# A change to a kernel

A Trainium2 kernel in raw Bass. Each change is traced through the code before it is run; then its result is given, and at the end why.

## The inputs

From the reference program:

~~~python
D_MODEL = 1024
BATCH = 1
SEQ = 256
DEPTH = 4
CHUNK = 64
N_MIXERS = 3
HEAD_DIM = 64
N_HEADS = D_MODEL // HEAD_DIM
D_FF = -(-8 * D_MODEL // (3 * 256)) * 256
RMS_EPS = 1e-6
ROPE_THETA = 10000.0
RW_DECAY_LORA = max(32, int(round(1.8 * D_MODEL ** 0.5 / 32)) * 32)
RW_AAA_LORA = max(32, int(round(1.8 * D_MODEL ** 0.5 / 32)) * 32)
RW_MV_LORA = max(32, int(round(1.3 * D_MODEL ** 0.5 / 32)) * 32)
RW_GATE_LORA = max(32, int(round(0.6 * D_MODEL ** 0.8 / 32)) * 32)
RW_GN_EPS = HEAD_DIM * 1e-5
SB_QBLOCK = 128
DS_TOPK_MAX = 256
DS_IDX_HEADS = 8
DS_IDX_DIM = 64
DS_QBLOCK = CHUNK
DS_IN_WIDTH = 3 * D_MODEL + DS_IDX_HEADS * DS_IDX_DIM + DS_IDX_DIM + DS_IDX_HEADS
N_RWKV = (DEPTH + 2) // 3
N_SB = (DEPTH + 1) // 3
N_DSA = DEPTH // 3
DEPTH_2 = 2
GRID_W = 64
CTX_LEN = 256
EPS = 1e-6
N_MOD = 9
D_FF_2 = 2816
CONV_A_W = 256
CONV_A_K = 3
SGU_W = 256
SGU_GROUPS = 4
SGU_GROUP_W = SGU_W // SGU_GROUPS
CHUNK_2 = 128
DA_HEADS = 4
DA_HEAD_DIM = 64
CONF_W = 256
def setup_inputs(seed=0):
    out = dict(first_inputs(seed))
    for name, value in second_inputs(seed + 1).items():
        if name != "x":
            out[name + "_2"] = value
    return out
def setup_inputs(seed=0):
    import zlib
    import numpy as np
    out = dict(_drawn_inputs(seed))
    spreads = {}
    factors = {'norm_mix': 3.098,
     'norm_ffn': 3.861,
     'rw_w1': 8.0,
     'rw_w2': 8.0,
     'rw_a0': 3.478,
     'rw_v0': 8.0,
     'rw_v1': 3.573,
     'rw_v2': 3.525,
     'rw_k_k': 5.325,
     'rw_k_a': 3.224,
     'rw_ln_w': 7.197,
     'rw_ln_b': 7.513,
     'ds_q_norm': 8.0,
     'ds_k_norm': 8.0,
     'norm_g_2': 4.588,
     'sgu_b_2': 56.1,
     'lam_p_2': 3.077,
     'subln_g_2': 200.0,
     'conf_db_2': 64.0,
     'conf_ln_g_2': 200.0,
     'conf_ln_b_2': 200.0,
     'final_g_2': 23.686}
    for name, (base, spread) in spreads.items():
        noise = np.random.default_rng([zlib.crc32(name.encode()), seed]).standard_normal(out[name].shape)
        drawn = base * np.exp(spread * noise) if base else spread * noise
        out[name] = jnp.asarray(drawn.astype(out[name].dtype))
    for name, factor in factors.items():
        out[name] = (out[name] * factor).astype(out[name].dtype)
    return out
~~~

## The kernel

This version passes the check below. Parts that the changes do not touch are left out, as marked.

~~~python
from contextlib import ExitStack, contextmanager
import numpy as np
import concourse.bass as bass
import concourse.mybir as mybir
F32 = mybir.dt.float32
F32R = mybir.dt.float32r
ACT = mybir.ActivationFunctionType
ALU = mybir.AluOpType
AX_X = mybir.AxisListType.X
P = 128
S = 256
TT = S // P
D = 1024
C = D // P
H = 16
DH = 64
# ... lines 17 to 19 left out
CHUNK = 64
NCH = S // CHUNK
L_W, L_A, L_G, L_V = 64, 64, 160, 32
IDX_H = 8
TOPK = S // 4
EPS = 1e-6
GN_EPS = DH * 1e-5
DECAY = float(np.exp(np.float64(-0.5)))
NEG = -3.0e38
TAKEN = -3.2e38
HIDE = -1.0e30
RING = 4
KPAN = 8
D2 = 2
N_MOD = 9
# ... lines 35 to 38 left out
CF_W, CF_K = 256, 31
# ... lines 40 to 51 left out
        self.seen = {}
# ... lines 53 to 56 left out
        self.seen[sem, name_of(eng)] = value
    def after(self, eng, sem, n=1):
        have = self.at(eng, sem) + n
        self.start(eng, sem, have)
        if (sem, name_of(eng)) in self.turns:
            i, per = self.turns[sem, name_of(eng)]
            assert have > 0
            return i * per + have
        return have if have > 0 else None
# ... lines 66 to 72 left out
        for sem, k in per.items():
# ... lines 74 to 77 left out
    def __init__(self, name, steps, panels, tokens_out=False, direct=False, by_chunk=False):
        self.name, self.steps, self.panels = name, steps, panels
# ... lines 80 to 84 left out
        self.tiles = TT if tokens_out else 1 + max(p[4] for p in panels)
# ... lines 86 to 88 left out
def dense(name, w, col, n_out, operand, kc=C, tokens_out=False):
    deep, width = (KPAN * P // S, S) if tokens_out else (KPAN, P)
    groups = [(k0, min(deep, kc - k0)) for k0 in range(0, kc, deep)]
    return Projection(name, n_out // width, [(w, col, k0, nk, 0, operand) for k0, nk in groups], tokens_out)
def by_chunk(name, w, operand):
    return Projection(name, C, [(w, 0, 0, 1, 0, operand)], by_chunk=True)
# ... lines 95 to 163 left out
def build(nc, a, out, CONST_AT):
# ... lines 165 to 171 left out
    with ExitStack() as ctx:
# ... lines 173 to 179 left out
        def sem(name):
            return ctx.enter_context(nc.semaphore(name))
        def v3(t, n=S):
            return t[:, :].rearrange("p (c t) -> p c t", t=n)
# ... lines 184 to 198 left out
        VEC3 = sb("VEC3", 12)
        ones = sb("ones", P)
        eps = sb("eps", 3)
# ... lines 202 to 207 left out
        W = []
# ... lines 209 to 213 left out
        OUTH = sb("OUTH", C * S, F32R, at=w_at[7])
        OUTL = sb("OUTL", C * S, F32R, at=w_at[8])
        SQSUM, SQLAST = (sb(f"sq{k}", S, at=w_at[5] + (C // 2 + k) * S * 4) for k in range(2))
# ... lines 217 to 224 left out
        bank = [ctx.enter_context(nc.psum_tensor(f"bank{i}", [P, 512], F32)) for i in range(8)]
        def const(name):
            o, n = CONST_AT[name]
            return cst[:, o:o + n]
# ... lines 229 to 234 left out
        after, repeat = counts.after, counts.repeat
# ... lines 236 to 261 left out
        bank_free = sem("bank_free")
        operand_ready = sem("operand_ready")
# ... lines 264 to 277 left out
        dve_step = sem("dve_step")
        act_step = sem("act_step")
        out_landed = sem("out_landed")
        head_in = sem("head_in")
        head_sums = sem("head_sums")
        head_taken = sem("head_taken")
        root_ready = sem("root_ready")
# ... lines 285 to 315 left out
        later_ready = sem("later_ready")
        logit_ready = sem("logit_ready")
        att_ready = sem("att_ready")
        heads_out = sem("heads_out")
# ... lines 320 to 325 stand in the diff
        small_landed = sem("small_landed")
        small_ready = sem("small_ready")
        h_ready = sem("h_ready")
        hi_part = sem("hi_part")
# ... lines 330 to 360 left out
        A = (AH_v[:, :, 0:S], AL_v)
        A_SHIFTED = (AH_v[:, :, 0:S + 2], AL_v)
        OUT = (v3(OUTH), v3(OUTL))
        HID = (v3(HH), v3(HL))
        BR = (v3(BRH), v3(BRL))
        G = {}
        order = []
        def plan(g):
            g.p0 = sum(x.n_panels for x in order)
            g.t0 = sum(x.n_tiles for x in order)
            order.append(g)
            G[g.name] = g
        def entire(name, w, operand):
            return dense(name, w, 0, D, operand)
        def plan_ffn(name, w_gate, gate_col, w_up, up_col, w_down, operand=A):
            plan(pair(f"{name}.up", w_gate, gate_col, C, w_up, up_col, C, F, operand, operand))
            plan(dense(f"{name}.down", w_down, 0, D, HID, kc=FC))
        for layer in range(DEPTH):
            if layer % 3 == 0:
                for j, n in enumerate("rkv"):
                    plan((by_chunk if n == "r" else entire)(f"rw{layer}.{n}", a["rw_w_rkv"][layer // 3, j], A))
                plan(Projection(f"ada{layer // 3}", ADA_GROUPS * RING // ADA_SETS,
                                [(a["w_ada_2"][layer // 3], 0, 0, C, 0, None)], direct=True))
                plan(dense(f"rw{layer}.out", a["rw_w_out"][layer // 3], 0, D, OUT))
            elif layer % 3 == 1:
                for j, n in enumerate("qkv"):
# ... lines 387 to 394 stand in the diff
            plan_ffn(f"ffn{layer}", a["ffn_w_gu"][layer], 0, a["ffn_w_gu"][layer], F, a["ffn_w_down"][layer])
        BRANCH = {"a": (0, CA_W), "b": (2, SG_W), "c": (4, DA_W), "d": (8, CF_W)}
        MERGE_ORDER = "abdc"
        FULL = [(0, "c"), (0, "x"), (1, "x")]
        def plan_mix(l, s):
            w = a["w_in_2"][l]
            pre = f"mix{l}{s}"
            if (l, s) not in FULL:
                plan(dense(f"{pre}.k", w, K_OFF, DA_W, OUT))
                plan(dense(f"{pre}.v", w, V_OFF, DA_W, OUT, tokens_out=True))
                return
            plan(dense(f"{pre}.d", w, D_OFF, 2 * CF_W, A))
            plan(dense(f"{pre}.ab", w, A_OFF, Q_OFF - A_OFF, A))
            plan(dense(f"{pre}.k", w, K_OFF, DA_W, A))
# ... lines 409 to 427 left out
        SUMS_AT, ROOT_AT, FILL_AT = {}, {}, {}
# ... lines 429 to 453 left out
        def load_panel(sp, g, s, slot, k=0):
            w, col, k0, nk, _, _ = g.panels[k]
            if g.by_chunk:
                sp.dma_start(raw[slot][:, 0:D], w[bass.ds(s * P, P), :]).then_inc(raw_landed[slot], 16)
# ... lines 458 to 468 left out
        def sp_direct(sp, name):
# ... lines 470 to 473 left out
            for rnd in range(ADA_GROUPS):
                if rnd == 1:
                    sp.wait_ge(panels_done, before)
                for j in range(RING):
# ... lines 478 to 482 left out
                    dst, landed = ada_slot(rnd, j)
# ... lines 484 to 502 left out
        def pool_panels(pool, name):
            g = G[name]
            def step(s, j):
                for k, (_, _, _, nk, _, _) in enumerate(g.panels):
# ... lines 507 to 509 left out
                    pool.tensor_tensor(wlo[slot][:, 0:n], raw[slot][:, 0:n], whi[slot][:, 0:n],
                                                   ALU.subtract).then_inc(lo_ready, 1)
# ... lines 512 to 516 left out
        def act_panels(act, name, work=None, by_hand=False, then=None):
            g = G[name]
            x_next, own = NORM_AFTER.get(name, (None, False))
            split_for = SPLIT_AFTER.get(name)
            at = order.index(g)
            following = order[at + 1] if at + 1 < len(order) else None
            def step(s, j):
                for k in range(g.pps):
                    act.wait_ge(panels_done, after(act, panels_done))
                    if work:
                        work(s, j, k)
                    q = j * g.pps + k + RING
                    if isinstance(s, int) and s * g.pps + k + RING >= g.n_panels:
                        if following and not following.direct:
                            act_round(act, following, s * g.pps + k + RING - g.n_panels)
                    else:
                        act_round(act, g, q)
                    if then:
                        then(s, j, k)
                if isinstance(s, int):
                    act_prepare(act, name, s)
                if split_for:
                    if s > 0:
                        act.wait_ge(bank_free, g.t0 + s)
                    act_high_parts(act, split_for, chunks_until(FFN[split_for].after_own, s))
                if x_next is not None and isinstance(s, int):
                    if own and s > squared[0]:
                        act.wait_ge(bank_free, g.t0 + s)
                    act_squares(act, x_next, s if own else min(C, squared[0] + 2))
            if by_hand:
                return lambda s: step(s, s % g.body)
            n = g.body * g.pps
            per = {panels_done: n, **{r: 16 * n // RING for r in raw_landed}}
            if work:
                per |= work.per
            if then:
                per |= then.per
            steps_of(act, g, per, step, peel=then is not None, last_straight=True)
        HALF_H, RSTD_BANK = (bank[5][:, 0:S], bank[6][:, 0:S]), bank[7][:, 0:S]
        def act_prepare(act, host, s):
# ... lines 557 to 572 left out
            if (host, s) in FILL_AT:
                name, chunks = FILL_AT[host, s]
# ... lines 575 to 581 left out
        def dve_prepare(dve, host, s):
# ... lines 583 to 589 left out
            if (host, s) in FILL_AT:
                name, chunks = FILL_AT[host, s]
# ... lines 592 to 609 left out
        squared = [0]
        high_made, low_made = [0], [0]
        SCALED, SQUARE = bank[5][:, 0:S], bank[5][:, S:2 * S]
        def chunks_until(own, s):
            return s if own or s == 0 else s + 1
        def act_high_parts(act, name, until):
            f = FFN[name]
            for c in range(high_made[0], until):
# ... lines 618 to 622 left out
                if f.gain is None:
                    dst, made = (SQLAST[:, :], last_square) if c == C - 1 else (SQUARE, hi_part)
# ... lines 625 to 676 left out
        def pe_panels(pe, name, fills=1, by_hand=False, chunked=False, chunk_ready=operand_ready, after_first=None):
# ... lines 678 to 685 left out
            def tokens_step(s, j):
                for k, (_, _, k0, nk, _, (oh, ol)) in enumerate(g.panels):
                    slot = (g.p0 + j * g.pps + k) % RING
                    pe.wait_ge(lo_ready, after(pe, lo_ready))
                    for tt in range(TT):
                        if k == 0:
                            free_bank()
                        ps = bank[(g.t0 + j * g.tiles + tt) % RING][:, 0:g.width]
# ... lines 694 to 700 left out
            def step(s, j):
# ... lines 702 to 704 left out
                for k, (_, _, k0, nk, tile, (oh, ol)) in enumerate(g.panels):
                    slot = (g.p0 + j * g.pps + k) % RING
                    ps = bank[(g.t0 + j * g.tiles + tile) % RING]
# ... lines 708 to 727 left out
        def pe_first_tiles(pe, name, n):
# ... lines 729 to 732 left out
            for c in range(C):
                pe.wait_ge(operand_ready, after(pe, operand_ready))
                for s in range(n):
                    slot = (g.p0 + s) % RING
                    ps = bank[(g.t0 + s) % RING][:, 0:S]
# ... lines 738 to 742 left out
        def dve_tiles(dve, name, take, per=None, by_hand=False):
            g = G[name]
            def step(s, j):
                dve.wait_ge(panels_done, after(dve, panels_done, g.pps))
                take(s, j, [bank[(g.t0 + j * g.tiles + t) % RING] for t in range(g.tiles)])
            if by_hand:
                return lambda s: step(s, s % g.body)
            steps_of(dve, g, {panels_done: g.body * g.pps, **{k: v * g.body for k, v in (per or {}).items()}}, step)
            dve.wait_ge(bank_free, tiles_of(name))
        def take_copy(dve, dst, scale=None):
            def take(s, j, banks):
                o = dst[:, bass.ds(s * S, S)]
                if scale is None:
                    dve.tensor_copy(o, banks[0][:, 0:S]).then_inc(bank_free, 1)
                else:
                    dve.tensor_scalar(o, banks[0][:, 0:S], scale, None, ALU.mult).then_inc(bank_free, 1)
            return take
        def take_tokens(dve, dst):
            def take(s, j, banks):
                for tt in range(TT):
                    dve.tensor_copy(dst[:, tt, bass.ds(s * S, S)], banks[tt][:, 0:S]).then_inc(bank_free, 1)
            return take
        def take_residual(dve, x, gate=None):
            def take(s, j, banks):
                o = x[:, bass.ds(s * S, S)]
                if gate is None:
                    dve.tensor_tensor(o, o, banks[0][:, 0:S], ALU.add).then_inc(bank_free, 1)
                else:
                    dve.scalar_tensor_tensor(o, banks[0][:, 0:S], gate[:, bass.ds(s, 1)], o,
                                                          ALU.mult, ALU.add).then_inc(bank_free, 1)
            return take
        def split(dve, src, dst=None):
            hi, lo = dst or A
            n = src.shape[1] // S
            src = src[:, :].rearrange("p (c t) -> p c t", t=S)
            dve.tensor_copy(hi[:, 0:n], src).then_inc(dve_step, 1)
            dve.wait_ge(dve_step, after(dve, dve_step))
            dve.tensor_tensor(lo[:, 0:n], src, hi[:, 0:n], ALU.subtract).then_inc(operand_ready, 1)
            dve.wait_ge(operand_ready, after(dve, operand_ready))
# ... lines 782 to 800 left out
        def dve_norm(dve, x, gain, h, shift=None, to_operand=True):
# ... lines 802 to 827 left out
        def tiles_of(name):
            return G[name].t0 + G[name].n_tiles
# ... lines 830 to 880 left out
        def pe_ffn_down(pe, name, by_hand=False):
# ... lines 882 to 884 left out
            def take(s, j, banks):
                dve.wait_ge(silu_ready, after(dve, silu_ready))
                o = bass.ds(s * S, S)
                dve.tensor_tensor(hidden, silu[j % 2][:, :], banks[1][:, 0:S], ALU.mult).then_inc(bank_free, 2)
                dve.wait_ge(bank_free, after(dve, bank_free, 2))
                dve.tensor_copy(HH[:, o], hidden).then_inc(dve_step, 1)
                dve.wait_ge(dve_step, after(dve, dve_step))
                dve.tensor_tensor(HL[:, o], hidden, HH[:, o], ALU.subtract).then_inc(hidden_ready, 1)
                dve.wait_ge(hidden_ready, after(dve, hidden_ready))
# ... lines 894 to 935 left out
        def pe_heads(pe, mat, src, chunks=C, first=4, ready=head_in):
            pe.wait_ge(ready, after(pe, ready))
            for c in range(chunks):
                mm = pe.matmul(bank[first + c // 2][:, (c % 2) * S:(c % 2 + 1) * S], mat, src[:, c * S:(c + 1) * S],
                               start=True, stop=True)
                if c % 2 or c == chunks - 1:
                    mm.then_inc(head_sums, 1)
        def dve_heads(dve, take, chunks=C, first=4):
            for c in range(0, chunks, 2):
                dve.wait_ge(head_sums, after(dve, head_sums))
                n = min(2, chunks - c) * S
                op = take(slice(c * S, c * S + n), bank[first + c // 2][:, 0:n])
            return op
        def act_inverse_root(act, t):
            act.activation(t, t, ACT.Ln).then_inc(act_step, 1)
            act.wait_ge(act_step, after(act, act_step))
            act.activation(t, t, ACT.Exp, scale=-0.5).then_inc(root_ready, 1)
        offset = sb("offset", 4)
        LAM = sb("LAM", 8)
        RW_H, RW_D, RW_XA, RW_XB, RW_R, RW_K, RW_A, RW_CUM, RW_G = W[0], W[1], W[2], CTX, W[3], W[4], W[6], W[7], W[8]
# ... lines 956 to 1355 left out
        def pe_rwkv(pe, layer):
# ... lines 1357 to 1387 left out
            for p in range(4):
                if p % 2 == 0:
                    pe.wait_ge(head_in, after(pe, head_in))
                for c in range(2):
                    cs = slice((2 * p + c) * S, (2 * p + c + 1) * S)
                    mm = pe.matmul(CENTRED[p][:, c * S:(c + 1) * S], CENTRE[:, :], RW_Y[:, cs], start=True, stop=True)
                mm.then_inc(centred, 1)
            for p in range(4):
                pe.wait_ge(centre_squares, after(pe, centre_squares))
                for c in range(2):
                    cs = slice((2 * p + c) * S, (2 * p + c + 1) * S)
# ... lines 1399 to 1405 left out
        def dve_scan(dve, layer):
# ... lines 1407 to 1414 left out
            for ch in range(NCH):
# ... lines 1416 to 1428 left out
                for lv in range(1, 6):
# ... lines 1430 to 1437 left out
                    if ch == 0 and lv < 5:
                        if lv == 1:
                            dve.wait_ge(lora_taken, after(dve, lora_taken, 8))
                        for c in (2 * lv - 2, 2 * lv - 1):
                            cs = slice(c * S, (c + 1) * S)
# ... lines 1443 to 1448 left out
                        dve.scalar_tensor_tensor(CENTRE[:, :], const("headones"), -1.0 / DH, const("ident"),
                                                 ALU.mult, ALU.add).then_inc(centre_made, 1)
                for k, h in enumerate(HALF):
                    dve.wait_ge(chunk_out, after(dve, chunk_out))
                    cs = slice(k * C // 2, (k + 1) * C // 2)
# ... lines 1454 to 1467 left out
        def dve_rwkv(dve, layer):
# ... lines 1469 to 1471 left out
            def mixed(k, dst):
                for c in range(C):
                    cs = slice(c * S, (c + 1) * S)
# ... lines 1475 to 1508 left out
            for c in range(C):
                cs = slice(c * S, (c + 1) * S)
# ... lines 1511 to 1525 left out
            for c in range(C):
                cs = slice(c * S, (c + 1) * S)
# ... lines 1528 to 1578 left out
        HS = TT * S
        def slots(t, n=4):
            return [t[:, k * HS:(k + 1) * HS] for k in range(n)]
        SB_AT = [sum(S - j * P for j in range(st)) for st in range(TT + 1)]
        SB_N = SB_AT[TT]
# ... lines 1584 to 1588 left out
        SB_BANK = (4, 5, 2, 3)
        def head_rows(hd):
            return slice(DH * (hd % 2), DH * (hd % 2) + DH), hd // 2
        def pe_sb(pe):
# ... lines 1593 to 1614 left out
            def output(hd):
                r, c = head_rows(hd)
                pe.wait_ge(att_ready, after(pe, att_ready))
                if hd % 2 == 0 and hd >= 4:
                    pe.wait_ge(heads_taken, after(pe, heads_taken))
# ... lines 1620 to 1643 left out
            pe.wait_ge(heads_taken, after(pe, heads_taken, 2))
            pe_panels(pe, "sb.out")
        def act_sb(act):
# ... lines 1647 to 1650 left out
            def softplus(pair_):
                for hd in pair_:
                    act.wait_ge(z_ready, after(act, z_ready))
                    act.activation(SB_SP[hd % 4], bank[SB_BANK[hd % 4]][:, 0:SB_N], ACT.Abs).then_inc(act_step, 1)
                for hd in pair_:
                    act.wait_ge(act_step, after(act, act_step))
                    act.activation(SB_SP[hd % 4], SB_SP[hd % 4], ACT.Exp, scale=-1.0).then_inc(act_step, 1)
                for hd in pair_:
                    act.wait_ge(act_step, after(act, act_step))
                    act.activation(SB_SP[hd % 4], SB_SP[hd % 4], ACT.Ln, bias=1.0).then_inc(exps_ready, 1)
            softplus(pairs[0])
            for g, pair_ in enumerate(pairs):
                if g + 1 < len(pairs):
                    softplus(pairs[g + 1])
                for hd in pair_:
                    act.wait_ge(logit_ready, after(act, logit_ready))
                    act.activation(SB_LOG[hd % 8], SB_LOG[hd % 8], ACT.Exp).then_inc(att_raw, 1)
# ... lines 1668 to 1670 left out
        def dve_sb(dve, layer):
# ... lines 1672 to 1675 left out
            def masked(hd):
                b = hd % 4
                dve.wait_ge(exps_ready, after(dve, exps_ready))
                ps = bank[SB_BANK[b]][:, 0:SB_N]
                dve.scalar_tensor_tensor(SB_SP[b], ps, 0.0, SB_SP[b], ALU.max, ALU.add).then_inc(dve_step, 1)
                dve.wait_ge(dve_step, after(dve, dve_step))
                dve.tensor_tensor(SB_MASKED[b], SB_SP[b], const("earlier"), ALU.mult).then_inc(later_in, 1)
                dve.tensor_tensor(SB_LOG[hd % 8], ps, SB_SP[b], ALU.subtract).then_inc(dve_step, 1)
                dve.wait_ge(dve_step, after(dve, dve_step))
                dve.wait_ge(later_in, after(dve, later_in))
            def logits(hd):
                dve.wait_ge(later_ready, after(dve, later_ready))
                o = SB_LOG[hd % 8]
                dve.tensor_tensor(o, o, bank[6 + hd % 2][:, 0:SB_N], ALU.subtract).then_inc(logit_ready, 1)
            def weights(hd):
                dve.wait_ge(att_raw, after(dve, att_raw))
                o = SB_LOG[hd % 8]
                dve.tensor_tensor(o, o, const("earlier"), ALU.mult).then_inc(att_ready, 1)
            def store(pair_):
                dve.wait_ge(heads_out, after(dve, heads_out))
                c = pair_[0] // 2
                dve.tensor_copy(O_[:, c * S:(c + 1) * S], bank[c % 2][:, 0:S]).then_inc(heads_taken, 1)
# ... lines 1698 to 1710 left out
            store(pairs[-1])
            dve.wait_ge(logit_ready, after(dve, logit_ready, H))
            dve.wait_ge(att_ready, after(dve, att_ready, H))
# ... lines 1714 to 1728 stand in the diff
        def sp_ds_small(sp):
            w = a["ds_w_in"][0]
            for k in range(2):
                sp.dma_start(
                    kiw[:, :].rearrange("p (c m) -> p c m", m=P)[:, :, k * DH:(k + 1) * DH],
                    w[:, DS_COLS:DS_COLS + DH].rearrange("(c p) m -> p c m", p=P)).then_inc(small_landed, 16)
            sp.dma_start(wiw[:, :].rearrange("p (c m) -> p c m", m=IDX_H),
# ... lines 1736 to 1742 stand in the diff
                               start=c == 0, stop=c == C - 1)
            mm.then_inc(small_ready, 1)
            for tt in range(TT):
                for c in range(C):
# ... lines 1747 to 1781 stand in the diff
                if hd >= 2:
                    pe.wait_ge(logit_ready, after(pe, logit_ready))
                for qt in range(TT):
                    mm = pe.matmul(bank[4 + hd % 2][:, qt * S:(qt + 1) * S], DS_Q[r, c * S + qt * P:c * S + (qt + 1) * P],
                                   DS_K[r, c * S:(c + 1) * S], start=True, stop=True)
                mm.then_inc(ds_z_ready, 1)
            def turn(hd):
                pe.wait_ge(att_ready, after(pe, att_ready))
                for qt in range(TT):
                    for st in range(TT):
                        mm = pe.transpose(bank[6 + hd % 2][:, st * S + qt * P:st * S + (qt + 1) * P],
                                          DS_L[hd % 4][:, qt * S + st * P:qt * S + (st + 1) * P], const("ident"))
                mm.then_inc(att_turned, 1)
            def output(hd):
                r, c = head_rows(hd)
                pe.wait_ge(att_turned_taken, after(pe, att_turned_taken))
                if hd % 2 == 0 and hd >= 4:
                    pe.wait_ge(heads_taken, after(pe, heads_taken))
                for st in range(TT):
                    mm = pe.matmul(bank[c % 2][r, 0:S], DS_V[:, st * D + hd * DH:st * D + (hd + 1) * DH],
# ... lines 1802 to 1808 left out
                turn(hd)
                if hd:
                    output(hd - 1)
# ... lines 1812 to 1843 stand in the diff
                for qt in range(TT):
                    l = DS_L[b][:, qt * S:(qt + 1) * S]
                    op = act.activation(l, l, ACT.Exp, bias=top[:, 4 * b + qt:4 * b + qt + 1],
# ... lines 1847 to 1857 left out
                if hd + 2 < H:
                    powers(hd + 2)
            act.wait_ge(heads_out, after(act, heads_out, 2))
# ... lines 1861 to 1955 stand in the diff
                if hd >= 4:
                    dve.wait_ge(att_turned, after(dve, att_turned))
                l = DS_L[b]
                dve.scalar_tensor_tensor(l, bank[4 + hd % 2][:, :], DH ** -0.5, SEL, ALU.mult, ALU.add).then_inc(dve_step, 1)
# ... lines 1960 to 1965 left out
            def weights(hd):
# ... lines 1967 to 1971 left out
                for qt in range(TT):
                    l = DS_L[b][:, qt * S:(qt + 1) * S]
                    op = dve.tensor_scalar(l, l, t[:, qt:qt + 1], None, ALU.mult)
                op.then_inc(att_ready, 1)
                dve.wait_ge(att_ready, after(dve, att_ready))
# ... lines 1977 to 1983 stand in the diff
            for hd in range(H):
                weights(hd)
                if hd + 2 < H:
                    logits(hd + 2)
                if hd % 2 == 0 and hd:
# ... lines 1989 to 1995 stand in the diff
        def table_view(name):
            t = a[name]
            if name == "rw_mix":
# ... lines 1999 to 2001 left out
            if name == "b_ada_2":
                return t.rearrange("l (n d) -> (l n) d", d=D)
# ... lines 2004 to 2010 left out
        def sp_setup(sp):
            sp.dma_start(cst[:, 0:IDENT], a["const"][:, 0:IDENT]).then_inc(const_landed, 16)
            sp.dma_start(XROWS[:, :].rearrange("p (a d) -> p a d", d=D),
                                          a["x"][0].rearrange("(a p) d -> p a d", p=P)).then_inc(x_rows_landed, 16)
            for name, at, k in VEC_ROWS:
                sp.dma_start(ROWS[at:at + k, 0:D], table_view(name)).then_inc(rows_landed, 16)
# ... lines 2017 to 2025 left out
        def sp_const_rest(sp):
            sp.dma_start(cst[:, IDENT:], a["const"][:, IDENT:]).then_inc(const_rest_landed, 16)
# ... lines 2028 to 2047 left out
        def pe_small_tables(pe):
# ... lines 2049 to 2051 left out
            pe.transpose(bank[5][:, 2 * NV2:2 * NV2 + 12], ROWS3[0:12, :], const("ident")[0:12, 0:12]).then_inc(vec_turned, 1)
            pe.wait_ge(vec_ready, after(pe, vec_ready, 2))
        def dve_turn_in(dve, dst, quarters=((0, 0), (1, 1), (2, 2), (3, 3))):
            for k, b in quarters:
                dve.wait_ge(x_turned, after(dve, x_turned))
                dve.tensor_copy(dst[:, k * 2 * S:(k + 1) * 2 * S], bank[b][:, :]).then_inc(x_ready, 1)
# ... lines 2058 to 2077 left out
        def dve_small_tables(dve):
            dve.wait_ge(vec_turned, after(dve, vec_turned))
            dve.tensor_copy(VEC2[:, :], bank[5][:, 0:2 * NV2])
            dve.tensor_copy(VEC3[:, :], bank[5][:, 2 * NV2:2 * NV2 + 12]).then_inc(vec_ready, 1)
            dve.wait_ge(vec_ready, after(dve, vec_ready))
        def act_setup(act):
# ... lines 2084 to 2087 left out
            op.then_inc(act_step, 1)
            act.wait_ge(act_step, after(act, act_step))
            act.wait_ge(consts_set, after(act, consts_set))
            act.activation(X_SUMS, X_SUMS, ACT.Sqrt, bias=eps[:, 0:1], scale=1.0 / D).then_inc(std_ready, 1)
# ... lines 2092 to 2104 left out
        def sp_out(sp):
            for tt in range(TT):
                sp.wait_ge(out_ready, after(sp, out_ready, 2))
                sp.dma_start(out[0, tt * P:(tt + 1) * P, :], OUTROWS[:, tt * D:(tt + 1) * D]).then_inc(out_landed, 16)
# ... lines 2109 to 2136 left out
        def dve_modulation(dve, l):
# ... lines 2138 to 2140 left out
            bias = VEC_v[:, :, row:row + N_MOD].rearrange("p c n -> p n c")
# ... lines 2142 to 2159 left out
        def gain(l, s, n):
# ... lines 2161 to 2210 left out
        def dve_ffn_turning(dve, name, l, turn=None):
# ... lines 2212 to 2214 left out
            between = {2: lambda: dve_lambda_out(dve, l)}
# ... lines 2216 to 2220 left out
        LN_SQ = W[2][:, 4 * S:6 * S]
        LN_STD = W[2][:, 6 * S:7 * S]
# ... lines 2223 to 2235 left out
        CONV, CONV_A = bank[7], bank[6]
# ... lines 2237 to 2248 left out
        def pe_total(pe, src, ps, chunks=2):
# ... lines 2250 to 2308 left out
        def act_diff(act, s):
            nk = S * len(keys_of(s))
            def powers(u):
                b = u % 2
                act.wait_ge(da_max, after(act, da_max))
                for m in range(2):
                    op = act.activation(DP[b][m][:, 0:nk], bank[4 + m][:, 0:nk], ACT.Exp, scale=DA_D ** -0.5,
                                        bias=da_top[:, 4 * b + m:4 * b + m + 1],
# ... lines 2317 to 2505 left out
            def over(name, k):
                return const(name).unsqueeze(1).to_broadcast([P, k, S])
            rot = W[6][:, 0:4 * S]
            def times_sin(c, ps):
                return dve.tensor_tensor(rot[:, c].rearrange("p (c t) -> p c t", t=S),
                                         ps.rearrange("p (c t) -> p c t", t=S), over("sin_axial", 2), ALU.mult)
# ... lines 2512 to 2604 left out
            def normed():
                divide().then_inc(head_in, 1)
                dve.wait_ge(head_in, after(dve, head_in))
# ... lines 2608 to 2651 left out
                def take(st, j, banks):
                    dve.wait_ge(silu_ready, after(dve, silu_ready))
                    o = MERGED[:, st * S:(st + 1) * S] if isinstance(st, int) else MERGED[:, bass.ds(st * S, S)]
                    if b == MERGE_ORDER[0]:
                        dve.tensor_tensor(o, silu[j % 2][:, :], banks[0][:, 0:S], ALU.mult).then_inc(bank_free, 2)
                        dve.wait_ge(bank_free, after(dve, bank_free, 2))
                        dve.memset(hid[:, 0:2], 0.0).then_inc(merged_step, 1)
                        dve.wait_ge(merged_step, after(dve, merged_step))
                    else:
                        dve.tensor_tensor(hid[:, :], silu[j % 2][:, :], banks[0][:, 0:S], ALU.mult).then_inc(bank_free, 2)
                        dve.wait_ge(bank_free, after(dve, bank_free, 2))
                        dve.tensor_tensor(o, o, hid[:, :], ALU.add).then_inc(merged_step, 1)
                        dve.wait_ge(merged_step, after(dve, merged_step))
# ... lines 2665 to 2858 left out
~~~

## The check

Each version is built for the chip and then run in the instruction-level simulator with its race detector on. The run must end, and the outputs must be finite and agree with the reference within bounds. A version can fail by a data race, a semaphore race, a deadlock, NaN or inf, wrong values, a read of memory that it has not written, or a refusal by the build. The simulator fills memory that was never written with NaN and refuses most reads of bytes that still belong to an earlier tile. The race detector takes semaphore waits and drains, with what follows from them, as order. Queue order serves between TensorE's matmuls and transposes, except in the row-tile case below; on another engine it does not order a compute instruction's write after an earlier compute instruction's read, whatever the distance. It also counts as data races, when nothing orders them, two engines on one PSUM bank and 32-partition quadrant, reads included; two matmuls from different row tiles of one tiling mode into one bank and quadrant; and two Pool instructions in which different Q7 cores both read or both write the same 16 partitions, the cores being counted from each operand's start partition. A wait on an engine's compute instruction covers its earlier compute instructions. Most reads of SBUF or PSUM bytes last written under another tensor's name are refused, padding included.

## Change 1, to the kernel above

~~~diff
--- before.py
+++ after.py
@@ -320,6 +320,9 @@
         heads_taken = sem("heads_taken")
         idx_ready = sem("idx_ready")
         idx_act = sem("idx_act")
+        ds_squared = sem("ds_squared")
+        ds_sums = sem("ds_sums")
+        ds_roots = sem("ds_roots")
         idx_taken = sem("idx_taken")
         att_turned = sem("att_turned")
         att_turned_taken = sem("att_turned_taken")
@@ -387,8 +390,8 @@
                     plan(dense(f"sb.{n}", a["sb_w_qkv"][0], j * D, D, A, tokens_out=n == "v"))
                 plan(dense("sb.out", a["sb_w_out"][0], 0, D, OUT))
             else:
+                plan(dense("ds.qi", a["ds_w_in"][0], 3 * D, IDX_H * DH, A))
                 plan(dense("ds.q", a["ds_w_in"][0], 0, D, A))
-                plan(dense("ds.qi", a["ds_w_in"][0], 3 * D, IDX_H * DH, A))
                 plan(dense("ds.k", a["ds_w_in"][0], D, D, A))
                 plan(dense("ds.v", a["ds_w_in"][0], 2 * D, D, A, tokens_out=True))
                 plan(dense("ds.out", a["ds_w_out"][0], 0, D, OUT))
@@ -1714,15 +1717,17 @@
             dve.wait_ge(heads_taken, after(dve, heads_taken, H // 2))
             split(dve, O_, OUT)
             dve_residual(dve, "sb.out", X)
-        DS_QI, DS_T = W[5], W[6]
-        DS_Q, DS_K, DS_V, DS_O = W[1], W[2], W[3], W[4]
+        DS_QI = W[5]
+        DS_Q, DS_K, DS_V = W[1], W[2], W[3]
+        DS_SINE, DS_SQ = {"q": W[4], "k": W[7]}, {"q": W[6], "k": W[8]}
+        DS_QI_SINE = W[8][:, 0:5 * S]
         kiw = sb("kiw", C * P, at=l_at)
         wiw = sb("wiw", C * IDX_H, at=l_at + C * P * 4)
         WI = sb("WI", TT * IDX_H)
-        SC, SC2, SEL = W[7][:, 0:HS], W[7][:, HS:2 * HS], W[7][:, 2 * HS:3 * HS]
-        IDX = [W[8][:, k * HS:(k + 1) * HS] for k in range(2)]
+        SC = SEL = W[5][:, 5 * S:5 * S + HS]
+        SC2 = bank[6][:, 0:HS]
         best = sb("best", TT * 8)
-        DS_L = slots(W[0])[0:2] + [SC, SC2]
+        DS_L = slots(W[0])[0:2] + slots(W[6])[0:2]
         DS_PT = slots(W[0])[2:4]
         top = sb("top", 4 * 2 * TT)
         DS_COLS = 3 * D + IDX_H * DH
@@ -1736,7 +1741,7 @@
                                          w[:, DS_COLS + DH:DS_COLS + DH + IDX_H].rearrange("(c p) m -> p c m", p=P)).then_inc(small_landed, 16)
         def pe_ds(pe):
             pe_norm(pe)
-            pe_panels(pe, "ds.q", chunked=True)
+            pe_panels(pe, "ds.qi", chunked=True)
             pe.wait_ge(small_landed, after(pe, small_landed, 48))
             for c in range(C):
                 mm = pe.matmul(bank[4][:, 0:S], kiw[:, c * P:(c + 1) * P], W[0][:, c * S:(c + 1) * S],
@@ -1747,35 +1752,47 @@
                     mm = pe.matmul(bank[5][:, tt * IDX_H:(tt + 1) * IDX_H], W[0][:, c * S + tt * P:c * S + (tt + 1) * P],
                                    wiw[:, c * IDX_H:(c + 1) * IDX_H], start=c == 0, stop=c == C - 1)
             mm.then_inc(small_ready, 1)
-            pe_panels(pe, "ds.qi", fills=0)
             def index(hd):
                 r, c = head_rows(hd)
-                if hd >= 2:
-                    pe.wait_ge(idx_act, after(pe, idx_act))
+                if hd >= 4:
+                    pe.wait_ge(idx_taken, after(pe, idx_taken))
                 for qt in range(TT):
-                    mm = pe.matmul(bank[4 + hd % 2][:, qt * S:(qt + 1) * S],
+                    mm = pe.matmul(bank[4 + hd % 4][:, qt * S:(qt + 1) * S],
                                    DS_QI[r, c * S + qt * P:c * S + (qt + 1) * P], DS_QI[r, 4 * S:5 * S],
                                    start=True, stop=True)
                 mm.then_inc(idx_ready, 1)
-            between = {0: lambda: pe_heads(pe, const("rot_head"), DS_QI, chunks=5),
-                       3: lambda: pe_heads(pe, const("headones"), DS_T),
-                       6: lambda: pe_heads(pe, const("rot_head"), DS_Q)}
+            def square_sums(squares):
+                pe.wait_ge(head_in, after(pe, head_in))
+                for c in range(C):
+                    mm = pe.matmul(bank[4 + c // 2][:, (c % 2) * S:(c % 2 + 1) * S], const("headones"),
+                                   squares[:, c * S:(c + 1) * S], start=True, stop=True)
+                    if c % 2:
+                        mm.then_inc(ds_sums, 1)
+            tile = pe_panels(pe, "ds.q", fills=0, by_hand=True)
+            for st in range(C):
+                tile(st)
+                if st == 0:
+                    pe_heads(pe, const("rot_head"), DS_QI_SINE, chunks=5)
+                if st == 2:
+                    pe.wait_ge(head_in, after(pe, head_in))
+                if 2 <= st < 6:
+                    index(2 * st - 4)
+                    index(2 * st - 3)
             tile = pe_panels(pe, "ds.k", fills=0, by_hand=True)
             for st in range(C):
                 tile(st)
-                if st in between:
-                    between[st]()
+                if st == 4:
+                    pe_heads(pe, const("rot_head"), DS_SINE["q"])
+                if st == 5:
+                    square_sums(DS_SQ["q"])
             tile = pe_panels(pe, "ds.v", fills=0, by_hand=True)
             for st in range(G["ds.v"].steps):
                 tile(st)
                 if st == 0:
-                    pe_heads(pe, const("headones"), DS_T)
-                elif st == 2:
-                    pe_heads(pe, const("rot_head"), DS_K)
+                    pe_heads(pe, const("rot_head"), DS_SINE["k"])
+                if st == 1:
+                    square_sums(DS_SQ["k"])
             pe.wait_ge(head_in, after(pe, head_in))
-            for hd in range(IDX_H):
-                index(hd)
-            pe.wait_ge(idx_act, after(pe, idx_act, 2))
             pe.wait_ge(bank_free, tiles_of("ds.v"))
             def scores(hd):
                 r, c = head_rows(hd)
@@ -1812,32 +1829,44 @@
             output(H - 1)
             pe.wait_ge(logit_ready, after(pe, logit_ready, 2))
             pe.wait_ge(heads_taken, after(pe, heads_taken, 2))
-            pe_panels(pe, "ds.out")
+            pe_panels(pe, "ds.out", chunked=True)
         def act_ds(act):
             act_norm(act, X, W[0])
-            act_panels(act, "ds.q")
             act_panels(act, "ds.qi")
+            def squares_of(n):
+                g = G[f"ds.{n}"]
+                def square(st, j, k):
+                    act.activation(DS_SQ[n][:, st * S:(st + 1) * S], bank[(g.t0 + j * g.tiles) % RING][:, 0:S],
+                                   ACT.Square).then_inc(ds_squared, 1)
+                return square
             def inverse_norms():
-                act.wait_ge(head_taken, after(act, head_taken))
-                act_inverse_root(act, DS_T[:, :])
-            def index(n):
+                for k in range(4):
+                    act.wait_ge(ds_sums, after(act, ds_sums))
+                    act.activation(bank[4 + k][:, :], bank[4 + k][:, :], ACT.Ln, bias=eps[:, 0:1],
+                                   scale=1.0 / DH).then_inc(act_step, 1)
+                for k in range(4):
+                    act.wait_ge(act_step, after(act, act_step))
+                    act.activation(bank[4 + k][:, :], bank[4 + k][:, :], ACT.Exp, scale=-0.5).then_inc(ds_roots, 1)
+            def index(hd):
                 act.wait_ge(idx_ready, after(act, idx_ready))
-                if n >= 2:
-                    act.wait_ge(idx_taken, after(act, idx_taken))
-                act.activation(IDX[n % 2], bank[4 + n % 2][:, :], ACT.Relu).then_inc(idx_act, 1)
-            tile = act_panels(act, "ds.k", by_hand=True)
+                o = bank[4 + hd % 4][:, :]
+                act.activation(o, o, ACT.Relu).then_inc(idx_act, 1)
+            tile = act_panels(act, "ds.q", squares_of("q"), by_hand=True)
             for st in range(C):
                 tile(st)
-                if st == 3:
+                if 3 <= st < 7:
+                    index(2 * st - 6)
+                    index(2 * st - 5)
+            tile = act_panels(act, "ds.k", squares_of("k"), by_hand=True)
+            for st in range(C):
+                tile(st)
+                if st == 6:
                     inverse_norms()
             tile = act_panels(act, "ds.v", by_hand=True)
             for st in range(G["ds.v"].steps):
                 tile(st)
-                if st == 0:
+                if st == 1:
                     inverse_norms()
-            for hd in range(IDX_H):
-                index(hd)
-            act.wait_ge(idx_taken, after(act, idx_taken, 2))
             def powers(hd):
                 b = hd % 4
                 act.wait_ge(logit_ready, after(act, logit_ready))
@@ -1861,95 +1890,106 @@
             act_panels(act, "ds.out")
         def dve_ds(dve, layer):
             dve_norm(dve, X, lambda c: vec("norm_mix", layer, c), W[0])
-            dve_tiles(dve, "ds.q", take_copy(dve, DS_Q))
-            dve.wait_ge(small_ready, after(dve, small_ready))
-            dve.tensor_copy(DS_QI[:, 4 * S:5 * S], bank[4][:, 0:S])
-            dve.wait_ge(small_ready, after(dve, small_ready))
-            dve.tensor_scalar(WI[:, :], bank[5][:, 0:TT * IDX_H], IDX_H ** -0.5 * DH ** -0.5, None, ALU.mult)
-            dve_tiles(dve, "ds.qi", take_copy(dve, DS_QI))
-            dve.memset(SC, 0.0).then_inc(head_in, 1)
-            dve.wait_ge(head_in, after(dve, head_in))
-            def rope(t, chunks=C):
-                n = chunks * S
-                def over(name, k):
-                    return const(name).unsqueeze(1).to_broadcast([P, k, S])
-                def times_sin(s, ps):
-                    k = (s.stop - s.start) // S
-                    return dve.tensor_tensor(DS_T[:, s].rearrange("p (c t) -> p c t", t=S),
-                                             ps.rearrange("p (c t) -> p c t", t=S), over("sin_head", k), ALU.mult)
-                dve_heads(dve, times_sin, chunks)
-                v = v3(t)[:, 0:chunks]
-                dve.tensor_tensor(v, v, over("cos_head", chunks), ALU.mult).then_inc(dve_step, 1)
-                dve.wait_ge(dve_step, after(dve, dve_step))
-                return dve.tensor_tensor(t[:, 0:n], t[:, 0:n], DS_T[:, 0:n], ALU.add)
-            def squares(t):
-                dve.tensor_tensor(DS_T[:, :], t[:, :], t[:, :], ALU.mult).then_inc(head_in, 1)
+            def take_angles(dst, sine, gain=None, squared=False):
+                def take(st, j, banks):
+                    ps, cs = banks[0][:, 0:S], slice(st * S, (st + 1) * S)
+                    if squared:
+                        dve.wait_ge(ds_squared, after(dve, ds_squared))
+                    for o, angle in ((sine, "sin_head"), (dst, "cos_head")):
+                        if gain is None:
+                            op = dve.tensor_tensor(o[:, cs], ps, const(angle), ALU.mult)
+                        else:
+                            op = dve.scalar_tensor_tensor(o[:, cs], ps, gain, const(angle), ALU.mult, ALU.mult)
+                    op.then_inc(bank_free, 1)
+                return take
+            def rotated(t, chunks=C):
+                dve_heads(dve, lambda c, ps: dve.tensor_tensor(t[:, c], ps, t[:, c], ALU.add), chunks).then_inc(head_in, 1)
                 dve.wait_ge(head_in, after(dve, head_in))
-            def mean_squares():
-                dve_heads(dve, lambda s, ps: dve.tensor_scalar(DS_T[:, s], ps, 1.0 / DH, EPS, ALU.mult, ALU.add)).then_inc(head_taken, 1)
-                dve.wait_ge(head_taken, after(dve, head_taken))
-            def normed(k, t):
-                dve.wait_ge(root_ready, after(dve, root_ready))
-                dve.scalar_tensor_tensor(t[:, :], t[:, :], VEC3[:, k:k + 1], DS_T[:, :], ALU.mult, ALU.mult).then_inc(head_in, 1)
+            def normed(t):
+                for k in range(4):
+                    dve.wait_ge(ds_roots, after(dve, ds_roots))
+                    o = t[:, 2 * k * S:2 * (k + 1) * S]
+                    op = dve.tensor_tensor(o, bank[4 + k][:, :], o, ALU.mult)
+                op.then_inc(head_in, 1)
                 dve.wait_ge(head_in, after(dve, head_in))
-            def rotated(t, chunks=C, signal=dve_step):
-                rope(t, chunks).then_inc(signal, 1)
-                dve.wait_ge(signal, after(dve, signal))
             def index(hd):
                 dve.wait_ge(idx_act, after(dve, idx_act))
                 for qt in range(TT):
                     o = SC[:, qt * S:(qt + 1) * S]
-                    op = dve.scalar_tensor_tensor(o, IDX[hd % 2][:, qt * S:(qt + 1) * S],
+                    op = dve.scalar_tensor_tensor(o, bank[4 + hd % 4][:, qt * S:(qt + 1) * S],
                                                   WI[:, qt * IDX_H + hd:qt * IDX_H + hd + 1], o, ALU.mult, ALU.add)
                 op.then_inc(idx_taken, 1)
                 dve.wait_ge(idx_taken, after(dve, idx_taken))
-            tile = dve_tiles(dve, "ds.k", take_copy(dve, DS_K), by_hand=True)
+            def hidden():
+                for qt in range(TT):
+                    for hh in range(2):
+                        seen = qt * P + (hh + 1) * CHUNK
+                        if seen < S:
+                            op = dve.memset(SC[hh * DH:(hh + 1) * DH, qt * S + seen:(qt + 1) * S], NEG)
+                op.then_inc(dve_step, 1)
+                dve.wait_ge(dve_step, after(dve, dve_step))
+                dve.tensor_copy(SC2, SC).then_inc(dve_step, 1)
+                dve.wait_ge(dve_step, after(dve, dve_step))
+            def top_eights(times):
+                for n in range(times):
+                    for qt in range(TT):
+                        op = dve.max(best[:, qt * 8:(qt + 1) * 8], SC2[:, qt * S:(qt + 1) * S])
+                    op.then_inc(dve_step, 1)
+                    dve.wait_ge(dve_step, after(dve, dve_step))
+                    for qt in range(TT):
+                        o = SC2[:, qt * S:(qt + 1) * S]
+                        op = dve.match_replace(o, best[:, qt * 8:(qt + 1) * 8], o, TAKEN)
+                    op.then_inc(dve_step, 1)
+                    dve.wait_ge(dve_step, after(dve, dve_step))
+            def selected():
+                dve.tensor_tensor(SC2, SC2, SC, ALU.is_equal).then_inc(dve_step, 1)
+                dve.wait_ge(dve_step, after(dve, dve_step))
+                dve.tensor_scalar(SEL, SC2, HIDE, None, ALU.mult).then_inc(head_in, 1)
+                dve.wait_ge(head_in, after(dve, head_in))
+            tile = dve_tiles(dve, "ds.qi", take_angles(DS_QI, DS_QI_SINE), by_hand=True)
+            for st in range(G["ds.qi"].steps):
+                tile(st)
+            dve.wait_ge(small_ready, after(dve, small_ready))
+            for o, angle in ((DS_QI_SINE, "sin_head"), (DS_QI, "cos_head")):
+                dve.tensor_tensor(o[:, 4 * S:5 * S], bank[4][:, 0:S], const(angle), ALU.mult)
+            dve.wait_ge(small_ready, after(dve, small_ready))
+            dve.tensor_scalar(WI[:, :], bank[5][:, 0:TT * IDX_H], IDX_H ** -0.5 * DH ** -0.5, None, ALU.mult).then_inc(dve_step, 1)
+            dve.wait_ge(dve_step, after(dve, dve_step))
+            dve.wait_ge(bank_free, tiles_of("ds.qi"))
+            dve.memset(SC, 0.0).then_inc(head_in, 1)
+            dve.wait_ge(head_in, after(dve, head_in))
+            rounds = TOPK // 8
+            tile = dve_tiles(dve, "ds.q", take_angles(DS_Q, DS_SINE["q"], VEC3[:, 0:1], True), by_hand=True)
             for st in range(C):
                 tile(st)
-                if st == 0:
+                if st == 1:
                     rotated(DS_QI, 5)
-                    squares(DS_Q)
-                elif st == 3:
-                    mean_squares()
-                elif st == 5:
-                    normed(0, DS_Q)
+                if 3 <= st < 7:
+                    index(2 * st - 6)
+                    index(2 * st - 5)
+                if st == 6:
+                    hidden()
+                if st == 7:
+                    top_eights(rounds // 4)
+            dve.wait_ge(bank_free, tiles_of("ds.q"))
+            tile = dve_tiles(dve, "ds.k", take_angles(DS_K, DS_SINE["k"], VEC3[:, 1:2], True), by_hand=True)
+            for st in range(C):
+                if st == 5:
+                    rotated(DS_Q)
+                tile(st)
+                if st < 3:
+                    top_eights(rounds // 4 if st < 2 else rounds - 3 * (rounds // 4))
+                if st == 3:
+                    selected()
             dve.wait_ge(bank_free, tiles_of("ds.k"))
-            rotated(DS_Q)
-            squares(DS_K)
+            normed(DS_Q)
             tile = dve_tiles(dve, "ds.v", take_tokens(dve, DS_V[:, :].rearrange("p (a m) -> p a m", m=D)), by_hand=True)
             for st in range(G["ds.v"].steps):
                 tile(st)
                 if st == 0:
-                    mean_squares()
+                    rotated(DS_K)
                 elif st == 1:
-                    normed(1, DS_K)
-                elif st == 2:
-                    rotated(DS_K, signal=head_in)
-            for hd in range(IDX_H):
-                index(hd)
-            for qt in range(TT):
-                for hh in range(2):
-                    seen = qt * P + (hh + 1) * CHUNK
-                    if seen < S:
-                        op = dve.memset(SC[hh * DH:(hh + 1) * DH, qt * S + seen:(qt + 1) * S], NEG)
-            op.then_inc(dve_step, 1)
-            dve.wait_ge(dve_step, after(dve, dve_step))
-            dve.tensor_copy(SC2, SC).then_inc(dve_step, 1)
-            dve.wait_ge(dve_step, after(dve, dve_step))
-            for n in range(TOPK // 8):
-                for qt in range(TT):
-                    op = dve.max(best[:, qt * 8:(qt + 1) * 8], SC2[:, qt * S:(qt + 1) * S])
-                op.then_inc(dve_step, 1)
-                dve.wait_ge(dve_step, after(dve, dve_step))
-                for qt in range(TT):
-                    o = SC2[:, qt * S:(qt + 1) * S]
-                    op = dve.match_replace(o, best[:, qt * 8:(qt + 1) * 8], o, TAKEN)
-                op.then_inc(dve_step, 1)
-                dve.wait_ge(dve_step, after(dve, dve_step))
-            dve.tensor_tensor(SEL, SC2, SC, ALU.is_equal).then_inc(dve_step, 1)
-            dve.wait_ge(dve_step, after(dve, dve_step))
-            dve.tensor_scalar(SEL, SEL, HIDE, None, ALU.mult).then_inc(dve_step, 1)
-            dve.wait_ge(dve_step, after(dve, dve_step))
+                    normed(DS_K)
             def logits(hd):
                 b = hd % 4
                 dve.wait_ge(ds_z_ready, after(dve, ds_z_ready))
@@ -1977,7 +2017,12 @@
             def store(hd):
                 dve.wait_ge(heads_out, after(dve, heads_out, 2))
                 c = hd // 2
-                dve.tensor_copy(DS_O[:, c * S:(c + 1) * S], bank[c % 2][:, 0:S]).then_inc(heads_taken, 1)
+                cs = slice(c * S, (c + 1) * S)
+                dve.tensor_copy(OUTH[:, cs], bank[c % 2][:, 0:S]).then_inc(dve_step, 1)
+                dve.wait_ge(dve_step, after(dve, dve_step))
+                dve.tensor_tensor(OUTL[:, cs], bank[c % 2][:, 0:S], OUTH[:, cs], ALU.subtract).then_inc(operand_ready, 1)
+                dve.wait_ge(operand_ready, after(dve, operand_ready))
+                dve.memset(best[:, 0:1], 0.0).then_inc(heads_taken, 1)
                 dve.wait_ge(heads_taken, after(dve, heads_taken))
             logits(0)
             logits(1)
@@ -1989,7 +2034,6 @@
                     store(hd - 1)
             store(H - 1)
             dve.wait_ge(att_turned, after(dve, att_turned, 4))
-            split(dve, DS_O, OUT)
             dve_residual(dve, "ds.out", X)
         ROWS, ROWS2, ROWS3, XROWS = W[0], W[8][:, 0:CF_W], W[8][:, CF_W:CF_W + P], W[2]
         OUTROWS = W[2]
~~~

### Trace

1. The diff in order.
- Three semaphores are added: `ds_squared`, `ds_sums`, `ds_roots`.
- `ds.qi` is planned before `ds.q`.
- Buffers: sines in W[4] and W[7], squares in W[6] and W[8], `DS_QI_SINE` in W[8][0:5S], `SC = SEL` in W[5][5S:7S], `SC2` in bank 6, and `DS_L[2:4]` in W[6].
- PE: `ds.qi` is chunked, small products use banks 4 and 5, `index` uses banks 4..7 during `ds.q`, the rotations and square sums of q and k run in `ds.k` and `ds.v`, and `ds.out` is chunked.
- ACT: squares per tile, roots in place in banks 4..7, Relu in place.
- DVE: `take_angles`, selection spread over tiles, and `store` straight into OUTH and OUTL.

2. Does the `head_in` chain pair up? DVE increments: memset of SC (1), `rotated(DS_QI, 5)` (2), `selected` (3), `rotated(DS_Q)` (4), `normed(DS_Q)` (5), `rotated(DS_K)` (6), `normed(DS_K)` (7). PE waits: `pe_heads(DS_QI_SINE)` (1), `st == 2` of ds.q (2), sine q (3), `square_sums` q (4), sine k (5), `square_sums` k (6), and the wait after ds.v (7). Each wait names the producer it needs, and seven meet seven.

3. Can these waits form a cycle? In ds.q, PE stops after tile 2 for value 2, which DVE gives after its tile 1; that needs three `head_sums` posted after PE tile 0. Five chunks post at c=1, 3, 4, and DVE loops c=0, 2, 4. In ds.k, PE stops after tile 4 for value 3, given after DVE tile 3. DVE then rotates before tile 5, so `square_sums` after PE tile 5 gets value 4. ACT reaches its roots after tile 6, past PE's sums. In ds.v, value 6 comes from DVE after step 0, and PE posted those head sums after its own step 0. No cycle here.

4. The index pipeline: PE issues heads 0,1 at st 2, 2,3 at st 3, 4,5 at st 4 and 6,7 at st 5. ACT and DVE take 0,1 at st 3 and 6,7 at st 6. Head 4 reuses bank 4 and waits `idx_taken` 1; head 7 waits 4. DVE accumulates heads 0,1 before its tile 4 and heads 2,3 after it. For its bank, PE tile 5 needs only the release of tile 1. Odd and even heads use different row tiles, but head hd and hd+4 share a parity, and neighbouring heads have different banks. That closes the row-tile question.

5. Is bank 6 shared while it holds SC2? `hidden` copies SC there after DVE `index(7)`, whose waits cover head 6's Relu and read. The rounds run at ds.q st 7 and ds.k st 0, 1, 2: 2+2+2+2 = 8 = 64/8. The next PE write into bank 6 is sine q, behind value 3, posted by the last op of `selected`. ACT's next access is the roots. Projection tiles stay in banks 0..3. Any prepare work hosted by these projections is left out, though `dve_ds` shows no prepare call.

6. Are the new PSUM operands legal? `max` and `match_replace` take SC2 fp32 with `best` in SBUF; `is_equal` takes one PSUM and one SBUF input; `take_angles` takes one PSUM input plus a pointer scalar. The Trainium skill's PSUM page allows one PSUM tensor input per VectorE instruction and 4-byte writes, and both hold. `selected` writes SEL over SC only after the wait following `is_equal`, which was SC's last read.

7. ACT and DVE both read a ds.q tile's bank, which the PSUM page counts as a collision if simultaneous. `dve.wait_ge(ds_squared, after(dve, ds_squared))` stands before DVE's reads, one increment per tile against one wait. `bank_free` fires on DVE's last read, so PE's reuse also follows ACT's read. PE's reads of DS_SQ follow all eight squares through DVE's `head_in`.

8. Roots: `ds_sums` fires at odd c, when both halves of a bank are written. Four Ln, four `act_step` waits, four Exp, then DVE waits `ds_roots` four times. Value 5 holds PE off those banks until `normed(DS_Q)` is done. `rotated` adds into t, written by DVE itself; the `bank_free` waits at tiles_of("ds.qi"), ("ds.q") and ("ds.k") close those, and the WI op's `dve_step` wait covers chunk 4.

9. Do the overlaid buffers race? SQSUM and SQLAST lie in W[5][4S:6S]; their norm use for ffn1 precedes ds.qi, and DVE writes there after small products or later. DS_SQ k overwrites DS_QI_SINE: ACT writes behind ds.k's `panels_done`, which follows PE's rotation read. DS_L in W[6] follows PE's read of DS_SQ q via the roots. OUTH and OUTL over W[7] and W[8] follow the rotation and the sums of k likewise.

10. `store`: OUTH copy, wait, OUTL subtract with `operand_ready`, wait, then memset of `best` posting `heads_taken`. Eight stores give eight `operand_ready`, and the chunked `pe_panels` waits once per chunk, C = 8. PE has six waits in `output` plus two, eight `heads_taken`. `best` is no longer read by then.

11. Values: q·gain·cos plus rot(q·gain·sin), then rstd. Moving sin inside the rotation needs sin equal on the paired rows, the usual table; the constants are left out. Gain acts on each element before the rotation, as before; rstd is constant over a head and commutes. Squares are of raw q, as before, and `eps[:, 0:1]` is the bias used with `1.0 / D` in setup, so it is a mean-square epsilon. WI scaling, masks and TAKEN are unchanged.

12. Chunked ds.qi has 512/128 = 4 steps, exactly RING, so after the first tiles perhaps no step remains; that handling is left out. SP's and Pool's order of issue and the place of `sp_ds_small` are also left out. PE now needs the small weights before ds.q; a placement after ds.k's loads would block, but no printed line shows it.

13. Weighing: no printed line yields a fault. The riskiest new access is SC2 in bank 6 beside the PE's heads, closed by `selected` posting `head_in` and PE's third wait. The residual risk lies in the unseen issue order and the sine table. A pass is forecast.

Verdict before the run: it passes the check (chance of passing: 77 in 100).

### Result

The version passed the check. It also gave the right result on a Trainium2 chip.

## Why change 1 passed

A near version failed with a data race:

~~~text
RaceCondition: Single-core race (core 0)
WRITE(W4_88) without proper synchronization with prior op READ(W4_88) which is PE instruction #7471, but this WRITE is only synchronized with PE instructions through #7466.
Prior Instruction I-16812 :  PE Matmult out=[dt.float32@bank6_set:[[512, 128], [1, 256]]] in=[dt.float32@W4_88_set+1024:[[2048, 128], [1, 256]], dt.float32@cst_74_set+256:[[3328, 128], [1, 128]]] start_tensor_calc=True stop_tensor_calc=True tile_size=(128, 128) tile_position=(0, 0) 
[cut]
~~~

From that version to this one:

~~~diff
--- before.py
+++ after.py
@@ -1718,6 +1718,7 @@
             split(dve, O_, OUT)
             dve_residual(dve, "sb.out", X)
-        DS_QI, DS_T = W[5], W[6]
-        DS_Q, DS_K, DS_V, DS_SINE = W[1], W[2], W[3], W[4]
+        DS_QI = W[5]
+        DS_Q, DS_K, DS_V = W[1], W[2], W[3]
+        DS_SINE, DS_SQ = {"q": W[4], "k": W[7]}, {"q": W[6], "k": W[8]}
         DS_QI_SINE = W[8][:, 0:5 * S]
         kiw = sb("kiw", C * P, at=l_at)
@@ -1761,9 +1762,9 @@
                                    start=True, stop=True)
                 mm.then_inc(idx_ready, 1)
-            def square_sums():
+            def square_sums(squares):
                 pe.wait_ge(head_in, after(pe, head_in))
                 for c in range(C):
                     mm = pe.matmul(bank[4 + c // 2][:, (c % 2) * S:(c % 2 + 1) * S], const("headones"),
-                                   DS_T[:, c * S:(c + 1) * S], start=True, stop=True)
+                                   squares[:, c * S:(c + 1) * S], start=True, stop=True)
                     if c % 2:
                         mm.then_inc(ds_sums, 1)
@@ -1782,14 +1783,14 @@
                 tile(st)
                 if st == 4:
-                    pe_heads(pe, const("rot_head"), DS_SINE)
+                    pe_heads(pe, const("rot_head"), DS_SINE["q"])
                 if st == 5:
-                    square_sums()
+                    square_sums(DS_SQ["q"])
             tile = pe_panels(pe, "ds.v", fills=0, by_hand=True)
             for st in range(G["ds.v"].steps):
                 tile(st)
                 if st == 0:
-                    pe_heads(pe, const("rot_head"), DS_SINE)
+                    pe_heads(pe, const("rot_head"), DS_SINE["k"])
                 if st == 1:
-                    square_sums()
+                    square_sums(DS_SQ["k"])
             pe.wait_ge(head_in, after(pe, head_in))
             pe.wait_ge(bank_free, tiles_of("ds.v"))
@@ -1833,8 +1834,8 @@
             act_norm(act, X, W[0])
             act_panels(act, "ds.qi")
-            def squares_of(name):
-                g = G[name]
+            def squares_of(n):
+                g = G[f"ds.{n}"]
                 def square(st, j, k):
-                    act.activation(DS_T[:, st * S:(st + 1) * S], bank[(g.t0 + j * g.tiles) % RING][:, 0:S],
+                    act.activation(DS_SQ[n][:, st * S:(st + 1) * S], bank[(g.t0 + j * g.tiles) % RING][:, 0:S],
                                    ACT.Square).then_inc(ds_squared, 1)
                 return square
@@ -1851,5 +1852,5 @@
                 o = bank[4 + hd % 4][:, :]
                 act.activation(o, o, ACT.Relu).then_inc(idx_act, 1)
-            tile = act_panels(act, "ds.q", squares_of("ds.q"), by_hand=True)
+            tile = act_panels(act, "ds.q", squares_of("q"), by_hand=True)
             for st in range(C):
                 tile(st)
@@ -1857,5 +1858,5 @@
                     index(2 * st - 6)
                     index(2 * st - 5)
-            tile = act_panels(act, "ds.k", squares_of("ds.k"), by_hand=True)
+            tile = act_panels(act, "ds.k", squares_of("k"), by_hand=True)
             for st in range(C):
                 tile(st)
@@ -1959,5 +1960,5 @@
             dve.wait_ge(head_in, after(dve, head_in))
             rounds = TOPK // 8
-            tile = dve_tiles(dve, "ds.q", take_angles(DS_Q, DS_SINE, VEC3[:, 0:1], True), by_hand=True)
+            tile = dve_tiles(dve, "ds.q", take_angles(DS_Q, DS_SINE["q"], VEC3[:, 0:1], True), by_hand=True)
             for st in range(C):
                 tile(st)
@@ -1972,5 +1973,5 @@
                     top_eights(rounds // 4)
             dve.wait_ge(bank_free, tiles_of("ds.q"))
-            tile = dve_tiles(dve, "ds.k", take_angles(DS_K, DS_SINE, VEC3[:, 1:2], True), by_hand=True)
+            tile = dve_tiles(dve, "ds.k", take_angles(DS_K, DS_SINE["k"], VEC3[:, 1:2], True), by_hand=True)
             for st in range(C):
                 if st == 5:
~~~

The riskiest place is the life of q's sine products. PE reads them only after ds.k's tile 4, at `pe_heads(pe, const("rot_head"), DS_SINE["q"])`, yet by then DVE's `take_angles` for ds.k has begun writing k's products. `DS_SINE, DS_SQ = {"q": W[4], "k": W[7]}, {"q": W[6], "k": W[8]}` gives each its own buffer.

In the near version both were W[4]. Its message names a read at offset 1024, which is 4 × 256, so chunk 4, into bank 6, which is 4 + 4//2. Matmul 7471 is five after 7466, fitting chunks 0 to 4 after tile 4's last matmul. The write is likely DVE's take of ds.k tile 4: its wait on `panels_done` covers tile 4's matmuls but not the rotation behind them. Tiles 0 to 3 come before `selected` posts `head_in`, so they are ordered, but would already have replaced q's chunks with k's (not run separately).

The squares had the same shape: ACT's ds.k squares would have overwritten q's before `square_sums`; the split closes that too (no message shows it).

The rule comes from the check and the message: a write needs a wait that covers another engine's earlier read.

The trace in hindsight. The forecast was right. The closest step is 9, which takes up the overlaid buffers, but it looks at buffers shared with other names and never asks whether q's data in W[4] and W[6] outlives ds.k's first tiles; steps 7 and 8 do not ask either, though step 1 lists the separate buffers. Step 13 names SC2 in bank 6 as the riskiest access; its guard is real, but the near version broke on W[4]. Steps 11 and 12 rested on left-out lines: the sine table, the four-step chunked ds.qi and the place of `sp_ds_small`. The pass settles those doubts for this input and, with the chip result, for that run.

To carry over. When a change delays the consumer of a staged buffer past the next projection's first tiles, check that this projection's writes go to other memory or wait for the delayed reads; a wait on the projection's own matmuls does not cover reads queued after them.
